# A change to a kernel

A Trainium2 kernel in raw Bass. Each change is traced through the code before it is run; then its result is given, and at the end why.

## The inputs

From the reference program:

~~~python
D_MODEL = 1024
BATCH = 1
SEQ = 256
DEPTH = 2
CTX_LEN = 256
GRID_W = 64
ROPE_BASE = 10000.0
NORM_EPS = 1e-6
LN_EPS = 1e-5
NEG_INF = -1e30
N_MOD = 9
FFN_RES = 0.5
D_FF = 2816
A_HEADS = 8
A_KV_HEADS = 2
A_HEAD_DIM = 64
A_WINDOW = 128
A_BLOCK = 128
B_CH = 512
B_KERNEL = 31
A_Q_W = A_HEADS * A_HEAD_DIM
A_KV_W = A_KV_HEADS * A_HEAD_DIM
AB_IN_W = A_Q_W + 2 * A_KV_W + 2 * B_CH
AB_OUT_W = A_Q_W + B_CH
C_HEADS = 8
C_Q_LORA = 256
C_KV_LORA = 256
C_NOPE = 128
C_ROPE = 64
C_V = 128
C_BLOCK = 128
kernel_name = "hybrid_prefix_dit_macaron_block"
_drawn_inputs = setup_inputs
def setup_inputs(seed: int = 0) -> dict:
    key = jax.random.key(seed)
    ks = jax.random.split(key, 32)
    f32 = jnp.float32
    n_even = (DEPTH + 1) // 2
    n_odd = DEPTH // 2
    def w(k, shape, fan_in, gain=1.0):
        return jax.random.normal(k, shape, f32) * (gain * fan_in ** -0.5)
    def ones_noise(k, shape):
        return 1.0 + 0.02 * jax.random.normal(k, shape, f32)
    def small(k, shape):
        return 0.02 * jax.random.normal(k, shape, f32)
    return {
        "x": jax.random.normal(ks[0], (BATCH, SEQ, D_MODEL), f32),
        "c": jax.random.normal(ks[1], (BATCH, D_MODEL), f32),
        "ctx": jax.random.normal(ks[2], (BATCH, CTX_LEN, D_MODEL), f32),
        "c_ctx": jax.random.normal(ks[3], (D_MODEL,), f32),
        "w_mod": w(ks[4], (DEPTH, D_MODEL, N_MOD * D_MODEL), D_MODEL, 0.5),
        "b_mod": small(ks[5], (DEPTH, N_MOD * D_MODEL)),
        "g_norm": ones_noise(ks[6], (DEPTH, 3, D_MODEL)),
        "ffn_w_in": w(ks[7], (DEPTH, 2, D_MODEL, 2 * D_FF), D_MODEL),
        "ffn_w_out": w(ks[8], (DEPTH, 2, D_FF, D_MODEL), D_FF),
        "ab_w_in": w(ks[9], (n_even, D_MODEL, AB_IN_W), D_MODEL),
        "a_sink": 0.5 * jax.random.normal(ks[10], (n_even, A_HEADS), f32),
        "b_w_dw": w(ks[11], (n_even, B_KERNEL, B_CH), B_KERNEL),
        "b_b_dw": small(ks[12], (n_even, B_CH)),
        "b_ln_g": ones_noise(ks[13], (n_even, B_CH)),
        "b_ln_b": small(ks[14], (n_even, B_CH)),
        "ab_w_out": w(ks[15], (n_even, AB_OUT_W, D_MODEL), AB_OUT_W),
        "c_w_dq": w(ks[16], (n_odd, D_MODEL, C_Q_LORA), D_MODEL),
        "c_g_q": ones_noise(ks[17], (n_odd, C_Q_LORA)),
        "c_w_uq": w(ks[18], (n_odd, C_Q_LORA, C_HEADS * (C_NOPE + C_ROPE)), C_Q_LORA),
        "c_w_dkv": w(ks[19], (n_odd, D_MODEL, C_KV_LORA + C_ROPE), D_MODEL),
        "c_g_kv": ones_noise(ks[20], (n_odd, C_KV_LORA)),
        "c_w_uk": w(ks[21], (n_odd, C_KV_LORA, C_HEADS * C_NOPE), C_KV_LORA),
        "c_w_uv": w(ks[22], (n_odd, C_KV_LORA, C_HEADS * C_V), C_KV_LORA),
        "c_w_o": w(ks[23], (n_odd, C_HEADS * C_V, D_MODEL), C_HEADS * C_V),
        "g_final": ones_noise(ks[24], (D_MODEL,)),
    }
def setup_inputs(seed=0):
    import zlib
    import numpy as np
    out = dict(_drawn_inputs(seed))
    spreads = {}
    factors = {'b_mod': 2.697,
     'g_norm': 8.0,
     'a_sink': 8.0,
     'b_b_dw': 28.725,
     'b_ln_g': 37.213,
     'b_ln_b': 41.964,
     'c_g_q': 8.0,
     'c_g_kv': 22.354,
     'g_final': 23.341}
    for name, (base, spread) in spreads.items():
        noise = np.random.default_rng([zlib.crc32(name.encode()), seed]).standard_normal(out[name].shape)
        drawn = base * np.exp(spread * noise) if base else spread * noise
        out[name] = __import__('jax').numpy.asarray(drawn.astype(out[name].dtype))
    for name, factor in factors.items():
        out[name] = (out[name] * factor).astype(out[name].dtype)
    return out
~~~

## The kernel

This version passes the check below. Parts that the changes do not touch are left out, as marked.

~~~python
from contextlib import ExitStack
import numpy as np
import concourse.bass as bass
from concourse import mybir
P = 128
D = 1024
DT = D // P
LAT, CTX = 256, 256
TOK = LAT + CTX
D_FF = 2816
GROUPS = (8, 8, 6)
SLAB = 2048
HALF = SLAB // 2
HEADS = 8
A_DIM, A_KV, B_CH, TAPS = 64, 2, 512, 31
CT = B_CH // P
PAD = TAPS // 2
NOPE, ROPE, C_V, LORA = 128, 64, 128, 256
N_MOD = 9
MODT = N_MOD * DT
GRID_W = 64
NORM_EPS, LN_EPS = 1e-6, 1e-5
NEG = -1e30
# ... lines 24 to 30 stand in the diff
N_SLABS = W_FFN3 + FFN_SLABS
FFN_W = (W_FFN0, W_FFN1, W_FFN2, W_FFN3)
FFN_STEPS = sum(GROUPS)
FFN_OUTS = 4 * len(GROUPS)
B_FFN = (0, FFN_OUTS + 4, 2 * FFN_OUTS + 4, 3 * FFN_OUTS + 8)
B_AB = FFN_OUTS
B_MLA = 3 * FFN_OUTS + 4
MOD_FIRST = 2 * DT
MOD_STEPS = FFN_SLABS - 4
MOD_PHASES = ((0, 1, 2, 3, 4), (0, 1, 2, 3, 4), (1,), ())
# ... lines 41 to 56 left out
V_G, V_BMOD, V_GF = 0, 48, 48 + 2 * MODT
V_BDW = V_GF + DT
# ... lines 59 to 63 left out
V_WDW = V_SINK + HEADS
N_VEC = V_WDW + CT * TAPS
C_ID, C_MASK, C_COS, C_SIN = 0, P, 3 * P, 3 * P + LAT
# ... lines 67 to 69 left out
def build(nc, tokens, cond, cond_cols, vecs, consts, wmod, wstream, out):
# ... lines 71 to 73 left out
    with ExitStack() as ctx:
        def sb(name, shape, dt=F32, where=ctx):
            return where.enter_context(nc.sbuf_tensor(name, shape, dt))
        def sem(name):
            return ctx.enter_context(nc.semaphore(name))
        xT = sb("xT", [P, DT, TOK])
        a_hi = sb("a_hi", [P, DT, TOK], F32R)
        a_lo = sb("a_lo", [P, DT, TOK], F32R)
        h_hi = sb("h_hi", [P, 8, TOK], F32R)
        h_lo = sb("h_lo", [P, 8, TOK], F32R)
        raw = sb("raw", [P, 2, SLAB])
        w_hi = sb("w_hi", [P, 2, SLAB], F32R)
        w_lo = sb("w_lo", [P, 2, SLAB], F32R)
# ... lines 87 to 99 left out
        rdiag = sb("rdiag", [P, 2, P])
# ... lines 101 to 104 left out
        vec = sb("vec", [P, N_VEC])
# ... lines 106 to 111 left out
        scale = sb("scale", [P, 6, 2, DT])
# ... lines 113 to 117 left out
        den = sb("den", [P, 32])
        esink = sb("esink", [P, 32])
        rinv = sb("rinv", [P, 32])
        rv = sb("rv", [P, 4])
        ri = sb("ri", [P, 4], I32)
        ry = sb("ry", [P, 4])
        hv = sb("hv", [P, 4])
        rt = sb("rt", [P, 4])
        with ExitStack() as turned:
            ab_pt_hi = sb("ab_pt_hi", [P, 2, 2, TOK], F32R, where=turned)
            ab_pt_lo = sb("ab_pt_lo", [P, 2, 2, TOK], F32R, where=turned)
        with ExitStack() as first:
            mring = sb("mring", [P, 4, D], where=first)
            cb = sb("cb", [P, 2, D], where=first)
            unread = sb("unread", [P, D], mybir.dt.bfloat16, where=first)
# ... lines 133 to 139 stand in the diff
        l_lo = sb("l_lo", [P, 3, TOK], F32R)
        conv = spare[:].rearrange("p (c n) -> p c n", c=CT)
        ident = cst[:, C_ID:C_ID + P]
# ... lines 143 to 150 left out
        AB_PT = [(x[:, 0], x[:, 1]) for x in (ab_pt_hi, ab_pt_lo)]
# ... lines 152 to 154 left out
        ps = [ctx.enter_context(nc.psum_tensor(f"ps{i}", [P, 512], F32)) for i in range(8)]
        OUTB = 4
        S_BANK, PT_BANK, O_BANK, NORM_BANK = (1, 4, 5), (6, 7), (0, 3), 6
        AB_S_BANK, AB_O_BANK, LN_BANK = (0, 1), 2, 3
        GLU_BANKS = ((4, 5), (6, 7), (4, 5), (4, 5))
# ... lines 160 to 166 left out
        raw_loaded = [sem(f"raw_loaded{i}") for i in range(2)]
        hi_ready = sem("hi_ready")
        lo_ready = sem("lo_ready")
        slab_done = sem("slab_done")
# ... lines 171 to 192 left out
        hhi_ready = sem("hhi_ready")
# ... lines 194 to 201 stand in the diff
        tap_add = sem("tap_add")
        step_done = sem("step_done")
        turned_done = sem("turned_done")
        rinv_ready = sem("rinv_ready")
        spread_done = sem("spread_done")
        spread_copy = sem("spread_copy")
        o_scaled = sem("o_scaled")
# ... lines 209 to 211 left out
        piece_lo = sem("piece_lo")
# ... lines 213 to 230 left out
        lat_copy = sem("lat_copy")
# ... lines 232 to 252 stand in the diff
            return slice(v * LAT, (v + 1) * LAT)
        def one_part(hi, lo, i):
# ... lines 255 to 267 stand in the diff
                n_step += 1
                MLA_SIGNAL.append((step_done, n_step))
# ... lines 270 to 314 left out
        AB_UNITS = ab_units()
        MLA_UNITS = units([(h, ((qt, 0),)) for h in range(HEADS) for qt in range(2)])
        AB_PAIRS = len(AB_UNITS) // 2
# ... lines 318 to 326 stand in the diff
            n = TOK // len(qts)
# ... lines 328 to 405 left out
        def _(pool):
# ... lines 407 to 409 left out
            def split_lo(w, slot):
                pool.wait_ge(hi_ready, w + 1)
                pool.tensor_tensor(w_lo[:, slot], raw[:, slot], w_hi[:, slot].bitcast(F32),
                                   ALU.subtract).then_inc(lo_ready, 1)
            def add_taps(first, last):
                for n in range(first, last):
                    c, tap = add_tap(n)
                    if n == 0:
                        pool.wait_ge(tap_first, 1)
                    if n == TAPS - 1:
                        pool.wait_ge(tap_first, 2)
                    pool.wait_ge(tap_prod, n + 1)
                    if n >= 1:
                        pool.wait_ge(tap_add, n)
                    pool.tensor_tensor(conv[:, c], conv[:, c], tap_slot(n), ALU.add).then_inc(tap_add, 1)
            def out_low(p):
                n = P * len(AB_UNITS[2 * p][1])
                pool.wait_ge(ot_hi, p + 1)
# ... lines 428 to 437 stand in the diff
                    add_taps(at, at + ADDS_AT[i])
                    at += ADDS_AT[i]
                if i >= 8 and i % 2 == 0:
                    out_low((i - 8) // 2)
            pool.wait_ge(lo_ready, W_MLA + 2)
# ... lines 443 to 449 left out
        def _(act):
            def split_hi(w, slot, base, i=None):
                value = 16 * (base // 2 + 1)
                act.wait_ge(raw_loaded[slot], value if i is None else i * 16 + value)
                act.activation(w_hi[:, slot], raw[:, slot], ACT.Copy).then_inc(hi_ready, 1)
# ... lines 455 to 505 left out
            def ffn(s, nt, tail):
                w, f, b = FFN_W[s], s * FFN_STEPS, B_FFN[s]
                for g, size in enumerate(GROUPS):
# ... lines 509 to 522 stand in the diff
                        continue
                    with act.Fori(0, 3, 2) as i:
                        for j in range(2):
                            act.wait_ge(slab_done, i + (w + j + 1))
                            act.wait_ge(raw_loaded[(w + j) % 2], i * 8 + 16 * ((w + j + 2) // 2 + 1))
# ... lines 528 to 588 left out
            def tap_products(first, last):
                for n in range(first, last):
                    c, tap = add_tap(n)
                    if n >= 3:
                        act.wait_ge(tap_add, n - 2)
                    act.activation(tap_slot(n).rearrange("p (v n) -> p v n", v=2), ypad[:, c, :, tap:tap + LAT],
                                   ACT.Copy, scale=vec[:, V_WDW + c * TAPS + tap:V_WDW + c * TAPS + tap + 1]) \
                       .then_inc(tap_prod, 1)
            def first_product(c, tap, bias):
                act.wait_ge(glu_done, c + 1)
                dst, src = conv[:, c].rearrange("p (v n) -> p v n", v=2), ypad[:, c, :, tap:tap + LAT]
                col = vec[:, V_WDW + c * TAPS + tap:V_WDW + c * TAPS + tap + 1]
                if bias:
                    act.activation(dst, src, ACT.Identity, bias=vec[:, V_BDW + c:V_BDW + c + 1],
                                   scale=col).then_inc(tap_first, 1)
# ... lines 604 to 610 stand in the diff
            def ab_high(j):
                bank, tile, (s, value), turn = AB_PIECES[j]
                if turn:
                    act.wait_ge(turned_done, AB_TURN[j])
                else:
                    act.wait_ge(s, value)
                act.activation(h_hi[:, tile], ps[bank][:], ACT.Copy).then_inc(piece_hi, 1)
            act.wait_ge(slab_done, w + 1)
            act.activation(v_rows, ps[1][:], ACT.Copy).then_inc(v_copy, 1)
            split_hi(G0, G0 % 2, G0)
            ab_high(0)
            act.wait_ge(slab_done, w + 2)
            ab_high(1)
# ... lines 624 to 634 stand in the diff
                    n = P * len(units[2 * p][1])
                    r0 = spread_at(p)
                    act.wait_ge(spread_done, p + 1)
                    if p >= 2:
                        act.wait_ge(o_scaled, p - 1)
                    act.activation(rspread[:, p % 2, 0:n], ps[AB_O_BANK][:, r0:r0 + n], ACT.Copy).then_inc(spread_copy, 1)
                if i < len(units):
# ... lines 642 to 645 left out
                    for b, (_, _, c0, width) in enumerate(spans(qts)):
                        col = cols[b]
                        last = act.activation(probs[:, i % 3, c0:c0 + width], ps[AB_S_BANK[i % 2]][:, c0:c0 + width],
                                              ACT.Exp, bias=nmax[:, col:col + 1], scale=A_DIM ** -0.5,
                                              accum_out=den[:, col:col + 1])
                    last.then_inc(exp_done, 1)
                    sink_cols = slice(cols[0], cols[-1] + 1, 2)
                    act.activation(esink[:, sink_cols], nmax[:, sink_cols], ACT.Exp,
                                   bias=vec[:, V_SINK + h:V_SINK + h + 1]).then_inc(sink_done, 1)
                if 2 <= i < len(units) + 2:
                    e = i - 2
                    act.wait_ge(pt_done, e + 1)
                    if e >= 4:
                        act.wait_ge(pv_done, e // 2 - 1)
                    act.activation(pt_unit(AB_PT[0], e, units[e][1]), pt_bank(e, units[e][1]),
                                   ACT.Copy).then_inc(pt_hi, 1)
                if i >= 7 and i % 2:
                    p = (i - 7) // 2
                    act.wait_ge(o_scaled, p + 1)
                    act.activation(ab_out(h_hi, p), onorm[:, p % 2, 0:P * len(units[2 * p][1])],
# ... lines 666 to 686 stand in the diff
                    at += ADDS_AT[i]
                if i in (LN_UNIT + 3, LN_UNIT + 4):
                    for c in (0, 1) if i == LN_UNIT + 3 else (2, 3):
# ... lines 690 to 692 left out
                        act.activation(sq[:, c % 2], conv[:, c], ACT.Square).then_inc(stat_sq, 1)
            def ln_emit(k):
                for dst in (full[:, k % 2], a_hi[:, 4 + k]):
                    last = act.activation(dst, xn[:, k % 2], ACT.Silu, bias=vec[:, V_LNB + k:V_LNB + k + 1],
# ... lines 697 to 703 stand in the diff
            for i, nt in ((0, LAT), (1, TOK)):
                act.wait_ge(slab_done, w + i + 1)
                for t in range(2):
                    dst = latent_copies[:, 0, t * LAT:(t + 1) * LAT] if i == 0 else latent_copies[:, 1 + t]
                    act.activation(dst, ps[2 * i + t][:, 0:nt], ACT.Copy).then_inc(lat_copy, 1)
# ... lines 709 to 741 left out
        def _(dve):
# ... lines 743 to 747 left out
            def mod_dot(slot, value, n):
                dve.wait_ge(mod_loaded[slot], value)
                dve.wait_ge(mod_first, n + 1)
                dve.tensor_tensor_reduce(unread[:], mring[:, slot], cb[:, 0], 1.0, 0.0,
                                         ALU.mult, ALU.add, stage[:, 0, slot:slot + 1]).then_inc(mod_first, 1)
                dve.tensor_tensor_reduce(mring[:, slot], mring[:, slot], cb[:, 1], 1.0, 0.0, ALU.mult, ALU.add,
                                         stage[:, 1, slot:slot + 1]).then_inc(mod_dots, 1)
# ... lines 755 to 903 left out
            def split_lo(w, slot, i=None):
                dve.wait_ge(hi_ready, w + 1 if i is None else i + (w + 1))
                dve.tensor_tensor(w_lo[:, slot], raw[:, slot], w_hi[:, slot].bitcast(F32),
                                  ALU.subtract).then_inc(lo_ready, 1)
            def ffn(s, nt, tail, n0=0, finals=()):
# ... lines 909 to 913 left out
                dve.wait_ge(lo_ready, w + 2)
                phase = 0
                for g, size in enumerate(GROUPS):
# ... lines 917 to 934 stand in the diff
                        n0 += 2 * size
                    phase += 1
                    w, f = w + size, f + size
                    if g < len(finals) and finals[g]:
                        dve.wait_ge(mod_cols, n0)
# ... lines 940 to 986 left out
            def dve_taps(first, last):
                for n in range(first, last):
                    c, tap = dve_tap(n)
                    sums, whole = tap_view(ps[LN_BANK][:]), tap_view(conv[:, c])
                    if n:
                        dve.wait_ge(conv_op, n)
                    if c == 3 and tap == OWN_TAPS:
                        dve.wait_ge(tap_add, CONV_ADDS)
                        dve.tensor_tensor(whole, sums, whole, ALU.add).then_inc(conv_op, 1)
                        continue
# ... lines 997 to 1003 stand in the diff
                        ins = dve.scalar_tensor_tensor(out=whole if tap == TAPS - 1 else sums, in0=x, scalar=col,
                                                       in1=sums, op0=ALU.mult, op1=ALU.add)
                    ins.then_inc(conv_op, 1)
# ... lines 1007 to 1015 left out
            def ab_low(j):
                bank, tile, _, _ = AB_PIECES[j]
                dve.wait_ge(piece_hi, j + 1)
                dve.tensor_tensor(h_lo[:, tile], ps[bank][:], h_hi[:, tile].bitcast(F32),
# ... lines 1020 to 1025 stand in the diff
            def attention(units, u0, factor, pt_hi_buf, pt_lo_buf, out_to):
                for i in range(len(units) + 6):
                    if i < len(units):
                        h, qts, at = units[i]
# ... lines 1030 to 1106 left out
            ab_low(2)
# ... lines 1108 to 1115 stand in the diff
                if i < len(units):
                    h, qts, cols = units[i]
# ... lines 1118 to 1125 left out
                if i == 0:
# ... lines 1127 to 1137 stand in the diff
                    e = i - 3
                    qts = units[e][1]
# ... lines 1140 to 1147 stand in the diff
                if i >= 2 and i % 2 == 0 and (i - 2) // 2 < AB_PAIRS:
                    p = (i - 2) // 2
                    b = pair_cols(p)
# ... lines 1151 to 1161 stand in the diff
                    dve.wait_ge(pv_done, p + 1)
# ... lines 1163 to 1169 left out
                    last.then_inc(o_scaled, 1)
                dve_taps(at, at + max(taps - 3, 0))
                at += max(taps - 3, 0)
# ... lines 1173 to 1178 stand in the diff
                if i in (LN_UNIT + 2, LN_UNIT + 3):
                    dve.wait_ge(ln_mean, 1)
                    for c in (0, 1) if i == LN_UNIT + 2 else (2, 3):
                        dve.scalar_tensor_tensor(out=conv[:, c], in0=ps[LN_BANK][:], scalar=-1.0 / B_CH,
                                                 in1=conv[:, c], op0=ALU.mult, op1=ALU.add).then_inc(ln_cent, 1)
# ... lines 1184 to 1190 left out
                    dve.tensor_tensor(ss[:, 0], ss[:, 0], ss[:, 1], ALU.add).then_inc(stat_add, 1)
# ... lines 1192 to 1199 stand in the diff
            dve.wait_ge(mod_cols, 2 * MODT)
# ... lines 1201 to 1227 left out
        def _(pe):
# ... lines 1229 to 1488 left out
            pe.wait_ge(act_const, 2)
# ... lines 1490 to 1521 stand in the diff
                    h, qts, _ = units[i]
                    if i == 0:
                        pe.wait_ge(piece_lo, 3)
# ... lines 1525 to 1529 left out
                    for qt, key0, c0, width in spans(qts):
                        parts = ab_chunks(h, qt, key0)
                        for n, (lhs, rhs) in enumerate(parts):
                            last = pe.matmul(bank[:, c0:c0 + width], lhs, rhs, start=n == 0, stop=n == len(parts) - 1,
                                             skip_group_check=True)
                        if qt < 2:
                            m0 = P * (1 - qt)
# ... lines 1537 to 1561 stand in the diff
                    pe.wait_ge(exp_done, e + 1)
                    if e == 0:
                        pe.wait_ge(glu_done, 2)
                    if e >= 2:
                        pe.wait_ge(pt_lo, e - 1)
                    for _, _, c0, width in spans(qts):
                        b = c0 // width
                        for k in range(width // P):
                            c = (k * len(qts) + b) * P
# ... lines 1571 to 1576 stand in the diff
                    n = len(qts) * P
# ... lines 1578 to 1600 left out
            def ab_operand(k, c):
# ... lines 1602 to 1608 stand in the diff
# ... lines 1609 to 1611 left out
            pe.wait_ge(lo_ready, w + 3)
# ... lines 1613 to 1691 left out
def _ffn_slabs(w_in, w_out):
    n = D_FF // P
    gate_up = _tiles(w_in, DT, P).reshape(2, n, P, HALF)
    w_out = _tiles(w_out, n, P)
    slabs, at = [], 0
    for size in GROUPS:
        slabs.append(gate_up[:, at:at + size].transpose(1, 2, 0, 3).reshape(size, P, SLAB))
        part = w_out[:, :, at:at + size].reshape(4, 2, P, size * P).transpose(0, 2, 1, 3).reshape(4, P, 2 * size * P)
        if part.shape[2] < SLAB:
            part = np.concatenate([part, np.zeros((4, P, SLAB - part.shape[2]), part.dtype)], axis=2)
        slabs.append(part)
        at += size
    return slabs
# ... lines 1705 to 1711 stand in the diff
                               ab_w_out[aq:]], axis=0)
# ... lines 1713 to 1720 stand in the diff
    kr = np.concatenate([c_w_dkv[:, LORA:], c_w_dkv[:, LORA:]], axis=1)
    kr = _tiles(kr, DT, P).reshape(P, HALF)
    mla = [_pairs(c_w_dq, DT), _pairs(c_w_dkv[:, :LORA], DT),
           np.concatenate([kr, uq[:, :HALF]], axis=1)[None], uq[:, HALF:][None],
# ... lines 1725 to 1731 stand in the diff
# ... lines 1732 to 1738 left out
    half = ROPE // 2
    inv = (np.float32(10000.0) ** (-np.arange(0, half, 2, dtype=np.float32) / np.float32(half))).astype(np.float32)
    row = (t // GRID_W).astype(np.float32)[:, None] * inv
    col = (t % GRID_W).astype(np.float32)[:, None] * inv
# ... lines 1743 to 1747 left out
    return np.ascontiguousarray(c, dtype=np.float32)
def kernel(x, c, ctx, c_ctx, w_mod, b_mod, g_norm, ffn_w_in, ffn_w_out, ab_w_in, a_sink, b_w_dw, b_b_dw,
# ... lines 1750 to 1753 left out
     ab_w_out, c_w_dq, c_g_q, c_w_uq, c_w_dkv, c_g_kv, c_w_uk, c_w_uv, c_w_o, g_final) = (
        np.asarray(a) for a in (x, c, ctx, c_ctx, w_mod, b_mod, g_norm, ffn_w_in, ffn_w_out, ab_w_in, a_sink, b_w_dw,
                                b_b_dw, b_ln_g, b_ln_b, ab_w_out, c_w_dq, c_g_q, c_w_uq, c_w_dkv, c_g_kv, c_w_uk,
                                c_w_uv, c_w_o, g_final))
    tokens = np.concatenate([x[0], ctx[0]], axis=0).T.reshape(DT, P, TOK).transpose(1, 0, 2)
    taps = b_w_dw[0].reshape(TAPS, CT, P).transpose(2, 1, 0).reshape(P, CT * TAPS)
# ... lines 1760 to 1762 left out
    arrays = {
# ... lines 1764 to 1768 left out
# ... lines 1769 to 1779 stand in the diff
# ... lines 1780 to 1782 left out
~~~

## The check

Each version is built for the chip and then run in the instruction-level simulator with its race detector on. The run must end, and the outputs must be finite and agree with the reference within bounds. A version can fail by a data race, a semaphore race, a deadlock, NaN or inf, wrong values, a read of memory that it has not written, or a refusal by the build. The simulator fills memory that was never written with NaN and refuses most reads of bytes that still belong to an earlier tile.

## Change 1, to the kernel above

~~~diff
--- before.py
+++ after.py
@@ -24,7 +24,7 @@
 FFN_SLABS = sum(g + 4 for g in GROUPS)
 W_FFN0 = 0
 W_AB = W_FFN0 + FFN_SLABS
-W_FFN1 = W_AB + 7 + 4
+W_FFN1 = W_AB + 9 + 4
 W_FFN2 = W_FFN1 + FFN_SLABS
 W_MLA = W_FFN2 + FFN_SLABS
 W_FFN3 = W_MLA + 6 + 4
@@ -133,7 +133,8 @@
             ypad = sb("ypad", [P, CT, 2, LAT + 2 * PAD], where=first)
             rspread = sb("rspread", [P, 2, LAT], where=first)
             onorm = sb("onorm", [P, 2, LAT], where=first)
-            rwide = sb("rwide", [P, 2, P], where=first)
+        y_hi = sb("y_hi", [P, 2, LAT + 2 * PAD], F32R)
+        y_lo = sb("y_lo", [P, 2, LAT + 2 * PAD], F32R)
         q_hi = sb("q_hi", [P, 7, TOK], F32R)
         q_lo = sb("q_lo", [P, 7, TOK], F32R)
         l_hi = sb("l_hi", [P, 3, TOK], F32R)
@@ -194,8 +195,12 @@
         hid_ready = sem("hid_ready")
         tile0_done = sem("tile0_done")
         out_free = [sem(f"out_free{i}") for i in range(2)]
+        gate_done = sem("gate_done")
         glu_sig = sem("glu_sig")
         glu_done = sem("glu_done")
+        y_hi_ready = sem("y_hi_ready")
+        y_lo_ready = sem("y_lo_ready")
+        conv_copy = sem("conv_copy")
         conv_op = sem("conv_op")
         tap_first = sem("tap_first")
         tap_prod = sem("tap_prod")
@@ -232,21 +237,20 @@
         y_ready = sem("y_ready")
         kr_zeros = sem("kr_zeros")
         stored = sem("stored")
-        OWN_TAPS = 16
+        OWN_TAPS = 12
         CONV_ADDS = 2 * (TAPS - 1) - OWN_TAPS
-        DVE_TAPS = 2 * TAPS + OWN_TAPS + 1
-        G0, G1, G2, Q23, G3 = (W_AB + 2 + n for n in range(5))
+        DVE_TAPS = TAPS + OWN_TAPS + 1
+        G0, G1, G2, G3, CA, Q23, CB = (W_AB + 2 + n for n in range(7))
         GLU_SLAB = (G0, G1, G2, G3)
-        SLAB_AT = {0: G2, 5: Q23, 10: G3}
-        TAPS_FIRST = 9
-        TAPS_AT = (4, 4, 4, 4, 3, 3, 4, 4, 4, 3, 4, 4, 4, 4, 0, 4, 4, 4, 4, 1)
-        ADDS_AT = (0, 3, 3, 3, 0, 3, 3, 3, 3, 3, 3, 3, 0, 0, 0, 3, 3, 3, 3, 2)
-        assert TAPS_FIRST + sum(TAPS_AT) == DVE_TAPS and sum(ADDS_AT) == CONV_ADDS
-        POOL_SLABS = {4: G3, 9: W_AB + 7, 14: W_AB + 8}
+        TAPS_AT = (2, 3, 4, 4, 3, 4, 4, 4, 3, 2, 1, 4, 4, 2)
+        ADDS_FIRST = 10
+        ADDS_AT = (3, 3, 3, 3, 1, 3, 3, 1, 0, 3, 3, 3, 3, 2, 2, 2)
+        assert sum(TAPS_AT) == DVE_TAPS and ADDS_FIRST + sum(ADDS_AT) == CONV_ADDS
+        POOL_SLABS = {4: CA, 8: Q23, 14: CB, 16: W_AB + 9, 20: W_AB + 10}
         def dve_tap(n):
-            return (0, n) if n < TAPS else (2, n - TAPS) if n < 2 * TAPS else (3, n - 2 * TAPS)
+            return (1, n) if n < TAPS else (3, n - TAPS)
         def add_tap(n):
-            return (1, n + 1) if n < TAPS - 1 else (3, n - (TAPS - 1) + OWN_TAPS + 1)
+            return (0, n + 1) if n < TAPS - 1 else (3, n - (TAPS - 1) + OWN_TAPS + 1)
         def tap_slot(n):
             return (ss[:, 0], ss[:, 1], tap_buf[:])[n % 3]
         def half(v):
@@ -255,13 +259,13 @@
             return [(slice(0, P), hi[:, i])], [(slice(0, P), hi[:, i], lo[:, i])]
         AB_PIECES = [(0, 4, (slab_done, W_AB + 1), True), (1, 5, (step_done, 1), False)]
         AB_PIECES += [(2 + t, t, (slab_done, W_AB + 2), True) for t in range(2)]
-        AB_PIECES += [(2 + t, t, (slab_done, Q23 + 1), True) for t in range(2, 4)]
+        AB_PIECES += [(5, 2, (step_done, 2), True), (5, 3, (slab_done, Q23 + 1), True)]
         N_AB = len(AB_PIECES)
         AB_TURN = (1, None, 2, 3, 4, 5)
         MLA_STEPS = [[("kr", 0)], [("q", 0), ("q", 1)], [("q", 2), ("q", 3)], [("q", 4), ("q", 5)]]
         MLA_STEPS += [[("kn", 2 * i), ("kn", 2 * i + 1)] for i in range(4)]
         MLA_STEPS += [[("v", 2 * i), ("v", 2 * i + 1)] for i in range(4)]
-        MLA_SIGNAL, n_step = [], 1
+        MLA_SIGNAL, n_step = [], 2
         for i in range(len(MLA_STEPS)):
             ends = {1: W_MLA + 3, 3: W_MLA + 4, 7: W_MLA + 5, 11: W_MLA + 6}.get(i)
             if ends is None:
@@ -318,9 +322,6 @@
         LN_UNIT = 20
         def spread_at(p):
             return 2 * P if len(AB_UNITS[2 * p][1]) == 1 else 0
-        def rinv_wide(p):
-            buf = (rdiag, rwide)[p % 2]
-            return buf[:, 0:len(AB_UNITS[2 * p][1])].rearrange("p b (u n) -> p b u n", u=2)
         def pair_cols(p):
             return slice(AB_UNITS[2 * p][2][0], AB_UNITS[2 * p + 1][2][-1] + 1)
         def spans(qts):
@@ -428,10 +429,15 @@
                 pool.tensor_tensor(ab_out(h_lo, p), onorm[:, p % 2, 0:n], ab_out(h_hi, p).bitcast(F32),
                                    ALU.subtract).then_inc(ot_lo, 1)
             pool.wait_ge(lo_ready, W_AB + 2)
-            for w in (G0, G1, G2, Q23):
+            for w in (G0, G1, G2):
                 split_lo(w, w % 2)
-            at = 0
+            add_taps(0, ADDS_FIRST)
+            split_lo(G3, G3 % 2)
+            at = ADDS_FIRST
             for i in range(len(AB_UNITS) + 7):
+                if i == 5:
+                    pool.wait_ge(y_hi_ready, 1)
+                    pool.tensor_tensor(y_lo[:], ypad[:, 2], y_hi[:].bitcast(F32), ALU.subtract).then_inc(y_lo_ready, 1)
                 if i in POOL_SLABS:
                     split_lo(POOL_SLABS[i], POOL_SLABS[i] % 2)
                 if i < len(ADDS_AT):
@@ -509,14 +515,14 @@
                     with act.Fori(0, size - 1, 2) as i:
                         for j in range(2):
                             act.wait_ge(slab_done, i + (w + j + 1))
-                            act.wait_ge(raw_loaded[(w + j) % 2], i * 8 + 16 * ((w + j + 2) // 2 + 1))
-                            act.activation(w_hi[:, (w + j) % 2], raw[:, (w + j) % 2],
-                                           ACT.Copy).then_inc(hi_ready, 1)
                             act.activation(sil[:, (f + j) % 2, 0:nt], ps[2 * ((f + j) % 2)][:, 0:nt],
                                            ACT.Silu).then_inc(sil_ready, 1)
                             act.wait_ge(pair_free, i + (f + j + 3))
                             act.activation(h_hi[:, ds(i + j, 1), 0:nt].rearrange("p a n -> p (a n)"),
                                            prod[:, (f + j) % 2, 0:nt], ACT.Copy).then_inc(hhi_ready, 1)
+                            act.wait_ge(raw_loaded[(w + j) % 2], i * 8 + 16 * ((w + j + 2) // 2 + 1))
+                            act.activation(w_hi[:, (w + j) % 2], raw[:, (w + j) % 2],
+                                           ACT.Copy).then_inc(hi_ready, 1)
                     w, f = w + size, f + size
                     if g == len(GROUPS) - 1:
                         tail(w, b)
@@ -604,7 +610,7 @@
                 else:
                     act.activation(dst, src, ACT.Copy, scale=col).then_inc(tap_first, 1)
             def glu_tanh(c):
-                act.wait_ge(slab_done, GLU_SLAB[c] + 1)
+                act.wait_ge(gate_done, c + 1)
                 if c:
                     act.wait_ge(glu_done, c)
                 act.activation(tanh_half, ps[GLU_BANKS[c][1]][:], ACT.Tanh, scale=0.5).then_inc(glu_sig, 1)
@@ -624,11 +630,14 @@
             ab_high(2)
             split_hi(G1, G1 % 2, G1)
             ab_high(3)
+            glu_tanh(0)
             act.wait_ge(slab_done, G0 + 1)
             split_hi(G2, G2 % 2, G2)
-            glu_tanh(0)
+            first_product(0, 0, True)
+            tap_products(0, ADDS_FIRST)
+            glu_tanh(1)
             units = AB_UNITS
-            at = 0
+            at = ADDS_FIRST
             for i in range(len(units) + 6):
                 if i >= 5 and i % 2 and (i - 5) // 2 < AB_PAIRS:
                     p = (i - 5) // 2
@@ -666,21 +675,36 @@
                                    ACT.Copy).then_inc(ot_hi, 1)
                 if i == 0:
                     act.wait_ge(slab_done, G1 + 1)
+                    split_hi(G3, G3 % 2, G3)
+                if i == 2:
+                    glu_tanh(2)
+                if i == 4:
+                    act.wait_ge(slab_done, G2 + 1)
+                    split_hi(CA, CA % 2, CA)
+                if i == 6:
+                    glu_tanh(3)
+                if i == 5:
+                    act.wait_ge(glu_done, 3)
+                    act.activation(y_hi[:], ypad[:, 2], ACT.Copy).then_inc(y_hi_ready, 1)
+                if i == 8:
+                    act.wait_ge(slab_done, G3 + 1)
                     split_hi(Q23, Q23 % 2, Q23)
-                    glu_tanh(1)
-                if i == 1:
-                    first_product(1, 0, True)
-                if i == 4:
-                    glu_tanh(2)
-                    split_hi(G3, G3 % 2, G3)
+                if i == 10:
+                    act.wait_ge(step_done, 2)
+                    ab_high(4)
+                if i == 14:
+                    act.wait_ge(slab_done, CA + 1)
+                    split_hi(CB, CB % 2, CB)
+                if i == 16:
+                    act.wait_ge(slab_done, Q23 + 1)
+                    split_hi(W_AB + 9, (W_AB + 9) % 2, W_AB + 9)
+                    ab_high(5)
+                if i == 20:
+                    act.wait_ge(slab_done, CB + 1)
+                    act.activation(conv[:, 2], ps[4][:], ACT.Identity, bias=vec[:, V_BDW + 2:V_BDW + 3],
+                                   scale=0.5).then_inc(conv_copy, 1)
+                    split_hi(W_AB + 10, (W_AB + 10) % 2, W_AB + 10)
                 if i == 9:
-                    act.wait_ge(slab_done, Q23 + 1)
-                    split_hi(W_AB + 7, (W_AB + 7) % 2, W_AB + 7)
-                    ab_high(4)
-                    ab_high(5)
-                if i == 14:
-                    glu_tanh(3)
-                    split_hi(W_AB + 8, (W_AB + 8) % 2, W_AB + 8)
                     first_product(3, OWN_TAPS, False)
                 if i < len(ADDS_AT):
                     tap_products(at, at + ADDS_AT[i])
@@ -697,7 +721,7 @@
                                           scale=vec[:, V_LNG + k:V_LNG + k + 1])
                 last.then_inc(nhi_ready, 1)
             norm_apply("ln", CT, ln_emit)
-            both_tail("ffn1", W_AB + 7, B_AB)
+            both_tail("ffn1", W_AB + 9, B_AB)
             ffn(1, TOK, lambda w, b: both_tail("ffn2", w, b))
             ffn(2, TOK, lambda w, b: both_tail("mla", w, b))
             w = W_MLA
@@ -917,18 +941,18 @@
                     with dve.Fori(0, size - 1, 2) as i:
                         for j in range(2):
                             slot = (f + j) % 2
-                            if phase in mods:
-                                mod_dot(2 * j, i * 8 + 16 * (n0 // 4 + 1), i * 2 + (n0 + 2 * j))
-                            split_lo(w + j + 2, (w + j) % 2, i)
                             dve.wait_ge(sil_ready, i + (f + j + 1))
                             dve.tensor_tensor(prod[:, slot, 0:nt], sil[:, slot, 0:nt], ps[2 * slot + 1][:, 0:nt],
                                               ALU.mult).then_inc(pair_free, 1)
                             if phase in mods:
-                                mod_dot(2 * j + 1, i * 8 + 16 * (n0 // 4 + 1), i * 2 + (n0 + 2 * j + 1))
+                                mod_dot(2 * j, i * 8 + 16 * (n0 // 4 + 1), i * 2 + (n0 + 2 * j))
                             dve.wait_ge(hhi_ready, i + (f + j + 1))
                             hi = h_hi[:, ds(i + j, 1), 0:nt].rearrange("p a n -> p (a n)").bitcast(F32)
                             lo = h_lo[:, ds(i + j, 1), 0:nt].rearrange("p a n -> p (a n)")
                             dve.tensor_tensor(lo, prod[:, slot, 0:nt], hi, ALU.subtract).then_inc(hid_ready, 1)
+                            split_lo(w + j + 2, (w + j) % 2, i)
+                            if phase in mods:
+                                mod_dot(2 * j + 1, i * 8 + 16 * (n0 // 4 + 1), i * 2 + (n0 + 2 * j + 1))
                         if phase in mods:
                             mod_store(i * 2 + n0, i * 2 + (n0 + 4))
                     if phase in mods:
@@ -997,7 +1021,7 @@
                     x, col = ypad[:, c, :, tap:tap + LAT], vec[:, V_WDW + c * TAPS + tap:V_WDW + c * TAPS + tap + 1]
                     if tap == 0:
                         dve.wait_ge(glu_done, c + 1)
-                        if c == 0:
+                        if c == 1:
                             dve.wait_ge(piece_lo, 4)
                         ins = dve.tensor_scalar(sums, x, col, vec[:, V_BDW + c:V_BDW + c + 1], ALU.mult, ALU.add)
                     else:
@@ -1020,6 +1044,7 @@
                                   ALU.subtract).then_inc(piece_lo, 1)
             def glu(c):
                 dve.wait_ge(glu_sig, c + 1)
+                dve.wait_ge(slab_done, GLU_SLAB[c] + 1)
                 dve.scalar_tensor_tensor(out=ypad[:, c, :, PAD:PAD + LAT], in0=tap_view(tanh_half), scalar=1.0,
                                          in1=tap_view(ps[GLU_BANKS[c][0]][:]), op0=ALU.add,
                                          op1=ALU.mult).then_inc(glu_done, 1)
@@ -1108,8 +1133,7 @@
             ab_turn(3)
             glu(0)
             ab_low(3)
-            at = TAPS_FIRST
-            dve_taps(0, at)
+            at = 0
             units = AB_UNITS
             for i in range(len(units) + 5):
                 taps = TAPS_AT[i] if i < len(TAPS_AT) else 0
@@ -1127,11 +1151,12 @@
                     glu(1)
                 if i == 4:
                     glu(2)
-                if i == 9:
+                if i == 8:
+                    glu(3)
+                if i == 10:
                     ab_turn(4)
+                if i == 16:
                     ab_turn(5)
-                if i == 14:
-                    glu(3)
                 dve_taps(at, at + min(taps, 1))
                 at += min(taps, 1)
                 if 3 <= i < len(units) + 3:
@@ -1140,8 +1165,9 @@
                     dve.wait_ge(pt_hi, e + 1)
                     dve.tensor_tensor(pt_unit(AB_PT[1], e, qts), pt_bank(e, qts),
                                       pt_unit(AB_PT[0], e, qts).bitcast(F32), ALU.subtract).then_inc(pt_lo, 1)
-                if i == 9:
+                if i == 10:
                     ab_low(4)
+                if i == 16:
                     ab_low(5)
                 dve_taps(at, at + max(min(taps - 1, 2), 0))
                 at += max(min(taps - 1, 2), 0)
@@ -1151,11 +1177,7 @@
                     dve.wait_ge(exp_done, 2 * p + 2)
                     dve.wait_ge(sink_done, 2 * p + 2)
                     link(dve.tensor_tensor(den[:, b], den[:, b], esink[:, b], ALU.add))
-                    if p >= 2:
-                        dve.wait_ge(spread_done, p - 1)
-                    dve.reciprocal(rinv_wide(p).rearrange("p b u n -> p (b u) n"),
-                                   den[:, b].unsqueeze(2).to_broadcast([P, 2 * len(units[2 * p][1]), A_DIM])) \
-                       .then_inc(rinv_ready, 1)
+                    dve.reciprocal(rinv[:, b], den[:, b]).then_inc(rinv_ready, 1)
                 if i >= 6 and i % 2 == 0:
                     p = (i - 6) // 2
                     n = P * len(units[2 * p][1])
@@ -1173,6 +1195,7 @@
                 if i == LN_UNIT:
                     dve.wait_ge(conv_op, DVE_TAPS)
                     dve.wait_ge(tap_add, CONV_ADDS)
+                    dve.wait_ge(conv_copy, 1)
                     link(dve.tensor_tensor(ss[:, 0], conv[:, 0], conv[:, 1], ALU.add))
                     link(dve.tensor_tensor(ss[:, 1], conv[:, 2], conv[:, 3], ALU.add))
                     dve.tensor_tensor(ss[:, 0], ss[:, 0], ss[:, 1], ALU.add).then_inc(ln_sum, 1)
@@ -1192,8 +1215,8 @@
                 if i == LN_UNIT + 6:
                     rsqrt(CALL["ln"], ps[LN_BANK][:, 0:4], 0, 1.0 / B_CH, LN_EPS)
             norm_apply("ln", LN_BANK, CT, TOK, lambda k: conv[:, k], lambda k: a_hi[:, 4 + k], lambda k: a_lo[:, 4 + k])
-            dve.wait_ge(lo_ready, W_AB + 9)
-            both_tail(1, "ffn1", W_AB + 7, B_AB)
+            dve.wait_ge(lo_ready, W_AB + 11)
+            both_tail(1, "ffn1", W_AB + 9, B_AB)
             n0 = ffn(1, TOK, lambda s, w, b: both_tail(s, "ffn2", w, b), n0, ((), (1, 0), (1, 1)))
             n0 = ffn(2, TOK, lambda s, w, b: both_tail(s, "mla", w, b), n0)
             assert n0 == 2 * MODT
@@ -1490,32 +1513,81 @@
             ffn(0, "ffn0", TOK, ffn_tail("ab"))
             w = W_AB
             head("ab", w)
-            def slab_products(slab, banks, first, last):
-                order = [(part, t, k) for part in ((0, 1), (2,)) for t in range(2) for k in range(DT)]
-                order = [(p, t, k) for part, t, k in order for p in part]
-                for n in range(first, last):
-                    part, t, k = order[n]
-                    if n == 0:
+            def slab_products(c, first, last):
+                slab = GLU_SLAB[c]
+                order = [(t, part, k) for t in (1, 0) for part in range(3) for k in range(DT)]
+                for t, part, k in order[first:last]:
+                    if (part, k) == (0, 0):
                         pe.wait_ge(hi_ready, slab + 1)
-                    if n == 4 * DT:
+                        if c >= 2:
+                            pe.wait_ge(glu_sig if t else glu_done, c if c == 3 else 1)
+                    if (part, k) == (2, 0):
                         pe.wait_ge(lo_ready, slab + 1)
                     lhs, rhs = (w_lo if part == 2 else w_hi), (a_lo if part == 1 else a_hi)
                     c0 = t * HALF + k * P
-                    ins = pe.matmul(ps[banks[t]][:], lhs[:, slab % 2, c0:c0 + P], rhs[:, k], start=part == 0 and k == 0,
+                    ins = pe.matmul(ps[GLU_BANKS[c][t]][:], lhs[:, slab % 2, c0:c0 + P], rhs[:, k],
+                                    start=part == 0 and k == 0, stop=part == 2 and k == DT - 1,
+                                    skip_group_check=True)
+                    if (part, k) == (2, DT - 1):
+                        ins.then_inc(gate_done if t else slab_done, 1)
+            def query_products(t, first, last):
+                order = [(part, k) for part in (0, 1, 2) for k in range(DT)]
+                for part, k in order[first:last]:
+                    if (part, k) == (0, 0) and t == 0:
+                        pe.wait_ge(hi_ready, Q23 + 1)
+                    if (part, k) == (2, 0) and t == 0:
+                        pe.wait_ge(lo_ready, Q23 + 1)
+                    lhs, rhs = (w_lo if part == 2 else w_hi), (a_lo if part == 1 else a_hi)
+                    c0 = t * HALF + k * P
+                    ins = pe.matmul(ps[5][:], lhs[:, Q23 % 2, c0:c0 + P], rhs[:, k], start=part == 0 and k == 0,
                                     stop=part == 2 and k == DT - 1, skip_group_check=True)
-                    if n == 6 * DT - 1:
+                    if (part, k) == (2, DT - 1):
+                        ins.then_inc(slab_done if t else step_done, 1)
+            def conv_products(slab, tap0, tap1, first, last):
+                order = [(part, tap) for part in (0, 1, 2) for tap in range(tap0, tap1)]
+                for part, tap in order[first:last]:
+                    if (part, tap) == (0, tap0):
+                        pe.wait_ge(hi_ready, slab + 1)
+                    if (part, tap) == (2, tap0):
+                        pe.wait_ge(lo_ready, slab + 1)
+                    lhs, rhs = (w_lo if part == 2 else w_hi), (y_lo if part == 1 else y_hi)
+                    c0 = (tap - tap0) * P
+                    ins = pe.matmul(ps[4][:].rearrange("p (v n) -> p v n", v=2), lhs[:, slab % 2, c0:c0 + P],
+                                    rhs[:, :, tap:tap + LAT], start=part == 0 and tap == 0,
+                                    stop=part == 2 and tap == TAPS - 1, skip_group_check=True)
+                    if (part, tap) == (2, tap1 - 1):
                         ins.then_inc(slab_done, 1)
             pe.wait_ge(v_copy, 1)
             for kt in range(4):
                 last = pe.transpose(ps[1][:, kt * P:(kt + 1) * P], v_rows[:, kt * P:(kt + 1) * P], ident)
             last.then_inc(step_done, 1)
-            slab_products(G0, GLU_BANKS[0], 0, 6 * DT)
-            slab_products(G1, GLU_BANKS[1], 0, 6 * DT)
+            slab_products(0, 0, 6 * DT)
+            slab_products(1, 0, 6 * DT)
             def ab_chunks(h, qt, k0):
                 r = slice(A_DIM * (h // 4), A_DIM * (h // 4 + 1))
                 hi, lo = [x[r, h % 4, qt * P:(qt + 1) * P] for x in (h_hi, h_lo)]
                 k_hi, k_lo = h_hi[r, 4, k0:TOK], h_lo[r, 4, k0:TOK]
                 return [(lo, k_hi), (hi, k_lo), (hi, k_hi)]
+            def projections(n):
+                i, first = n // 2, 6 * (n % 2)
+                if i < 8:
+                    slab_products(2 + i // 4, 12 * (i % 4) + first, 12 * (i % 4) + first + 6)
+                elif i < 10:
+                    if n == 16:
+                        pe.wait_ge(glu_sig, 4)
+                    query_products(0, 12 * (i - 8) + first, 12 * (i - 8) + first + 6)
+                elif i < 14:
+                    if n == 20:
+                        pe.wait_ge(glu_done, 4)
+                        pe.wait_ge(y_hi_ready, 1)
+                        pe.wait_ge(y_lo_ready, 1)
+                    conv_products(CA, 0, 16, 12 * (i - 10) + first, 12 * (i - 10) + first + 6)
+                elif i < 16:
+                    if n == 28:
+                        pe.wait_ge(piece_lo, 5)
+                    query_products(1, 12 * (i - 14) + first, 12 * (i - 14) + first + 6)
+                elif i < 20:
+                    conv_products(CB, 16, TAPS, 12 * (i - 16) + first, 12 * (i - 16) + first + 6)
             units = AB_UNITS
             for i in range(len(units) + 4):
                 if i < len(units):
@@ -1537,25 +1609,7 @@
                             last = pe.matmul(bank[:, m0:m0 + P], ident_r[:], mask_r[:, qt], start=False, stop=True,
                                              skip_group_check=True)
                     last.then_inc(scores_done, 1)
-                if i >= 5 and i % 2:
-                    p = (i - 5) // 2
-                    pe.wait_ge(rinv_ready, p + 1)
-                    if p >= 1:
-                        pe.wait_ge(o_scaled, p)
-                    cols = (rdiag, rwide)[p % 2]
-                    for b in range(len(units[2 * p][1])):
-                        c0 = spread_at(p) + b * P
-                        last = pe.matmul(ps[AB_O_BANK][:, c0:c0 + P], cols[:, b], ident, start=True, stop=True)
-                    last.then_inc(spread_done, 1)
-                for first, slab in SLAB_AT.items():
-                    if first <= i < first + 4:
-                        if i == 0:
-                            pe.wait_ge(glu_done, 1)
-                        if i == 5:
-                            pe.wait_ge(glu_done, 3)
-                        if i == 10:
-                            pe.wait_ge(piece_lo, N_AB)
-                        slab_products(slab, (4, 5), 12 * (i - first), 12 * (i - first + 1))
+                projections(2 * i)
                 if 2 <= i < len(units) + 2:
                     e = i - 2
                     qts = units[e][1]
@@ -1571,6 +1625,20 @@
                             last = pe.transpose(ps[PT_BANK[e % 2]][:, c:c + P],
                                                 probs[:, e % 3, c0 + k * P:c0 + (k + 1) * P], ident)
                     last.then_inc(pt_done, 1)
+                if i >= 5 and i % 2:
+                    p = (i - 5) // 2
+                    pe.wait_ge(rinv_ready, p + 1)
+                    if p >= 1:
+                        pe.wait_ge(o_scaled, p)
+                    for b in range(len(units[2 * p][1])):
+                        c0 = spread_at(p) + b * P
+                        for u in range(2):
+                            col = units[2 * p + u][2][b]
+                            last = pe.matmul(ps[AB_O_BANK][A_DIM * u:A_DIM * (u + 1), c0:c0 + P],
+                                             rinv[:, col:col + 1].to_broadcast([P, A_DIM]), ident,
+                                             start=True, stop=True, skip_group_check=True)
+                    last.then_inc(spread_done, 1)
+                projections(2 * i + 1)
                 if i >= 5 and i % 2:
                     p = (i - 5) // 2
                     qts = units[2 * p][1]
@@ -1602,7 +1670,7 @@
                 if k < LATE:
                     return h_hi[:, O_TILE[k], c], h_lo[:, O_TILE[k], c]
                 return a_hi[:, k, c], a_lo[:, k, c]
-            both_tail("ffn1", B_AB, W_AB + 7, DT, ab_operand, ab_inputs)
+            both_tail("ffn1", B_AB, W_AB + 9, DT, ab_operand, ab_inputs)
             ffn(1, "ffn1", TOK, ffn_tail("ffn2"))
             ffn(2, "ffn2", TOK, ffn_tail("mla"))
             w = W_MLA
@@ -1705,7 +1773,7 @@
 def _pairs(w, rows):
     t = _tiles(w, rows, P)
     return t.reshape(t.shape[0] // 2, 2, P, rows * P).transpose(0, 2, 1, 3).reshape(-1, P, 2 * rows * P)
-def _stream(ffn_w_in, ffn_w_out, ab_w_in, ab_w_out, c_w_dq, c_w_uq, c_w_dkv, c_w_uk, c_w_uv, c_w_o):
+def _stream(ffn_w_in, ffn_w_out, ab_w_in, w_dw, ab_w_out, c_w_dq, c_w_uq, c_w_dkv, c_w_uk, c_w_uv, c_w_o):
     aq, akv = HEADS * A_DIM, A_KV * A_DIM
     wq = ab_w_in[:, :aq].reshape(D, 2, 4, A_DIM).transpose(0, 2, 1, 3).reshape(D, aq)
     ab_w_out = np.concatenate([ab_w_out[:aq].reshape(2, 4, A_DIM, D).transpose(1, 0, 2, 3).reshape(aq, D),
@@ -1713,8 +1781,11 @@
     wa, wg = ab_w_in[:, aq + 2 * akv:aq + 2 * akv + B_CH], ab_w_in[:, aq + 2 * akv + B_CH:]
     wconv = np.concatenate([wa.reshape(D, CT, 1, P), wg.reshape(D, CT, 1, P)], axis=2).reshape(D, 2 * B_CH)
     half, glu = aq // 2, 2 * P
-    wab = np.concatenate([ab_w_in[:, aq:aq + 2 * akv], wq[:, :half], wconv[:, :3 * glu], wq[:, half:],
-                          wconv[:, 3 * glu:]], axis=1)
+    wab = np.concatenate([ab_w_in[:, aq:aq + 2 * akv], wq[:, :half], wconv], axis=1)
+    taps = np.zeros((P, 2 * SLAB), np.float32).reshape(P, 2 * SLAB // P, P)
+    taps[np.arange(P), :TAPS, np.arange(P)] = w_dw[:, 2 * P:3 * P].T
+    taps = taps.reshape(P, 2, SLAB).transpose(1, 0, 2)
+    ab = [_pairs(wab, DT), taps[:1], _pairs(wq[:, half:], DT), taps[1:], _pairs(ab_w_out, DT)]
     uq = c_w_uq.reshape(LORA, HEADS, NOPE + ROPE)
     uq = np.concatenate([uq[:, :, :NOPE].reshape(LORA, -1), uq[:, :, NOPE:].reshape(LORA, -1)], axis=1)
     uq = _tiles(uq, 2, P).transpose(1, 0, 2, 3).reshape(P, 3 * HALF)
@@ -1725,7 +1796,7 @@
            _tiles(c_w_uk, 2, P).transpose(1, 0, 2, 3).reshape(1, P, SLAB),
            c_w_uv.reshape(2, P, D).transpose(1, 0, 2).reshape(1, P, SLAB),
            _pairs(c_w_o, DT)]
-    slabs = (_ffn_slabs(ffn_w_in[0, 0], ffn_w_out[0, 0]) + [_pairs(wab, DT), _pairs(ab_w_out, DT)]
+    slabs = (_ffn_slabs(ffn_w_in[0, 0], ffn_w_out[0, 0]) + ab
              + _ffn_slabs(ffn_w_in[0, 1], ffn_w_out[0, 1]) + _ffn_slabs(ffn_w_in[1, 0], ffn_w_out[1, 0])
              + mla + _ffn_slabs(ffn_w_in[1, 1], ffn_w_out[1, 1]))
     return np.concatenate(slabs, axis=0)
@@ -1769,11 +1840,11 @@
         "wmod": np.concatenate([w_mod[0][:, :MOD_FIRST * P].reshape(2, 4, P, 2, DT, P).transpose(4, 0, 2, 1, 3, 5)
                                 .reshape(MOD_FIRST, P, D),
                                 w_mod.transpose(0, 2, 1).reshape(2 * MODT, P, D)[MOD_FIRST:]], axis=0),
-        "wstream": _stream(ffn_w_in, ffn_w_out, ab_w_in[0], ab_w_out[0], c_w_dq[0], c_w_uq[0], c_w_dkv[0], c_w_uk[0],
+        "wstream": _stream(ffn_w_in, ffn_w_out, ab_w_in[0], b_w_dw[0], ab_w_out[0], c_w_dq[0], c_w_uq[0], c_w_dkv[0], c_w_uk[0],
                            c_w_uv[0], c_w_o[0]),
     }
     arrays = {k: np.ascontiguousarray(a) for k, a in arrays.items()}
-    nc = bacc.Bacc("TRN2", target_bir_lowering=False, num_devices=1)
+    nc = bacc.Bacc("TRN2", target_bir_lowering=False, num_devices=1, dynamic_dma_scratch_size=8192)
     args = [nc.dram_tensor(k, a.shape, mybir.dt.from_np(a.dtype), kind="ExternalInput").ap()
             for k, a in arrays.items()]
     out = nc.dram_tensor("out", [P, DT, LAT], mybir.dt.float32, kind="ExternalOutput").ap()
~~~

### Trace

1. Hunks in order.
 - `W_FFN1 = W_AB + 9 + 4`: two more weight slabs.
 - `rwide` goes; `y_hi`, `y_lo` [P,2,286] F32R are added after the `first` block.
 - New semaphores: `gate_done`, `y_hi_ready`, `y_lo_ready`, `conv_copy`.
 - Tap tables, `add_tap`, `dve_tap`, `POOL_SLABS`: channel tile 2 leaves the tap lists.
 - `AB_PIECES`: tiles 2 and 3 both use bank 5; `n_step` starts at 2.
 - `rinv_wide` goes.
 - Pool: early `add_taps`, then `y_lo` at i=5.
 - ACT `ffn`: the split moves behind the activations.
 - ACT: `glu_tanh` waits on `gate_done`; the loop schedule is new, with `y_hi` at i=5 and the bank 4 copy at i=20.
 - DVE `ffn`: `split_lo` moves last.
 - DVE: `glu` waits on `slab_done`; `glu`, `ab_turn`, `ab_low` move; a narrow reciprocal replaces the wide one; the LN stage waits on `conv_copy`.
 - PE: `slab_products`, `query_products`, `conv_products`, `projections`; the spread matmul writes 64-row halves.
 - Host: diagonal tap slabs, new stream order, `dynamic_dma_scratch_size=8192`.

2. Does the stream match the indices? `wab` has 256 + 256 + 1024 = 1536 columns. At 256 a slab this is 6 slabs: kv, q01, G0..G3 at W_AB+0..5. Then come CA (+6), Q23 (+7), CB (+8), and four output slabs from +9. The total is 13 = 9 + 4. FFN_SLABS = 34, so W_FFN1 = 47, odd like the former 45. Slots agree: CA takes G2's slot after `slab_done, G2 + 1`, Q23 takes G3's, CB takes CA's, +9 takes Q23's, +10 takes CB's.

3. Are the tap counts right? DVE_TAPS = 31 + 12 + 1 = 44. TAPS_AT sums 2+3+4+4+3+4+4+4+3+2+1+4+4+2 = 44. CONV_ADDS = 60 - 12 = 48. ADDS_AT sums 3+3+3+3+1+3+3+1+0+3+3+3+3+2+2+2 = 38, and 10 more come first, giving 48. Both asserts hold.

4. Is the diagonal slab right? `taps[np.arange(P), :TAPS, np.arange(P)]` has shape (P, 31), which matches `w_dw[:, 2 * P:3 * P].T`. Slab 0 holds taps 0..15 and slab 1 holds 16..30 with one zero block. `conv_products(CB, 16, TAPS, ...)` has 45 entries; the last call slices 42..48 and reaches (2, 30), which increments `slab_done`. The factor 0.5 undoes tanh+1. The scaling inside `vec` is left out.

5. Banks 4 and 5. G2's gate half (bank 5) waits `glu_sig` 1 and its value half (bank 4) waits `glu_done` 1. G3 waits 3 and 3. Query tile 2 into bank 5 waits `glu_sig, 4`, the taps into bank 4 wait `glu_done, 4`, and query tile 3 waits `piece_lo, 5`, which follows `ab_low(4)`. Each new matmul group is behind the last reader of its bank.

6. Could the new ACT waits lock? Before the loop `glu_tanh(1)` needs `gate_done` 2 from PE's preamble. At ACT i=2, `gate_done` 3 comes after `slab_products(2, 0, 24)`, which ends at PE i=1. At i=6, `gate_done` 4 comes at the end of PE i=5. The tap products before the loop need Pool's adds, and Pool enters them after splitting G0, G1, G2, all of which ACT has already issued. No cycle shows in the printed waits.

7. Spread. `rinv[:, b]` has its own columns per pair, so dropping the wait on `spread_done` leaves no overwrite of unread columns. Head u's column spreads to partitions 64u..64u+63, at quadrant boundaries. Identity as the moving operand gives out[m, n] = rinv[n], the needed row. `start=True` clears only the written quadrants, and both spread halves precede the PV group of that trip.

8. The removed `pe.wait_ge(piece_lo, N_AB)` at i=10 also stood ahead of scores for tiles 2 and 3. A remaining wait may be in lines 1525 to 1529, which are left out; nothing is concluded.

9. Where do `y_hi` and `y_lo` live? The order is `with ExitStack() as turned:` holding `ab_pt_hi`, `ab_pt_lo`, which closes; then `with ExitStack() as first:` holding `mring` onward, which closes; then `y_hi`, `y_lo`, `q_hi`. A tensor is deallocated when its context exits, so all three groups start at the same base byte B.
 - `ab_pt_hi`: 2·2·512·4 = 8192 bytes, B..B+8192; `ab_pt_lo`: B+8192..B+16384.
 - `y_hi`: 2·286·4 = 2288 bytes, B..B+2288; `y_lo`: about B+2300..B+4600.
 - `mring` takes B..B+16384, `cb` the next 8192, so `ypad` is clear of both.
 Formerly `q_hi` stood at B, and the names q and l belong to the later MLA layer.

10. Is `ab_pt_hi` in use while y is live? `AB_PT` gives its halves `x[:, 0]` (B..B+4096) and `x[:, 1]`. `y_hi` lies wholly in the first half; `y_lo` covers nearly all the rest of it and about 500 bytes of the second. ACT writes `pt_unit(AB_PT[0], e, ...)` from i=2 to the end of the units, and PE's PV products read it from PE i=5. `y_hi` is written at ACT i=5 and read by `conv_products` for PE i=10..19. The lifetimes overlap fully.

11. Does some wait separate them? ACT's `y_hi` write is preceded only by `act.wait_ge(glu_done, 3)`. PE's PV of the first pairs, which reads the turned probabilities from i=5, signals `pv_done`; ACT tests it only at `if e >= 4`, that is from i=6. The i=5 write is therefore unordered with PE's first PV reads. Pool's `y_lo` write waits only `y_hi_ready` and likewise lands in bytes that ACT writes for `pt_hi` and PE reads. Later, ACT's `pt_hi` writes at i=10..19 have no wait on the tap matmuls reading `y_hi`: `pv_done` names earlier PE work. Engines are ordered only by semaphores, so these are races, and the y values are overwritten as well.

12. Remaining places. The FFN reorders keep their waits: `hid_ready` needs `hhi_ready`, issued earlier in the same ACT trip, and `split_lo` follows `hi_ready`. The LN sum waits `conv_copy, 1`, which closes the bank 4 result. The halved DMA scratch frees 8 KiB against the 4576 bytes added after `first`.

13. Weighing: schedule, indices and banks trace clean, but the new y tiles share bytes with the live `ab_pt_hi`. The unordered `y_hi` write at ACT i=5 against PE's PV reads is met first; wrong values would come only afterwards. The forecast is a data race. The doubt is the allocator's placement, which the overlay of `turned` and `first` supports.

Verdict before the run: it fails with a data race (chance of passing: 14 in 100).

### Result

The version failed with a data race.

~~~text
RaceCondition: Single-core race (core 0)
READ(ab_pt_hi) without proper synchronization with prior op WRITE(y_hi) which is Activation instruction #193, but this READ is only synchronized with Activation instructions through #188.
Prior Instruction I-1018 : ACT Activation wait:S[glu_done]>=3 out=[dt.float32r@y_hi_set:[[572, 128], [1, 572]]] in=[dt.float32@ypad_set+1144:[[2288, 128], [1, 572]], 0, 1, 0] func=ActivationFunctionType.Copy  update:S[y_hi_ready]++1
Current Instruction I-7849 :  PE Matmult wait:S[spread_copy]>=1 out=[dt.float32@ps2_set:[[512, 128], [1, 256]]] in=[dt.float32r@ab_pt_hi_set:[[2048, 128], [1, 256]], dt.float32r@h_lo_set+2560:[[4096, 128], [1, 128]]] start_tensor_calc=True stop_tensor_calc=False tile_size=(128, 128) tile_position=(0, 0) 
~~~

## Trying a fix

Steps 9 to 11 found it: instruction #193 writes `y_hi` over the half of `ab_pt_hi` that the `ps2` matmul reads, synchronized only through #188. The y tiles need bytes outside both overlays. Separately, `TAPS_AT[13]` likely deadlocks: its merge needs 48 adds, finished only at trip 15.

~~~diff
--- before.py
+++ after.py
@@ -124,4 +124,6 @@
         hv = sb("hv", [P, 4])
         rt = sb("rt", [P, 4])
+        y_hi = sb("y_hi", [P, 2, LAT + 2 * PAD], F32R)
+        y_lo = sb("y_lo", [P, 2, LAT + 2 * PAD], F32R)
         with ExitStack() as turned:
             ab_pt_hi = sb("ab_pt_hi", [P, 2, 2, TOK], F32R, where=turned)
@@ -134,6 +136,4 @@
             rspread = sb("rspread", [P, 2, LAT], where=first)
             onorm = sb("onorm", [P, 2, LAT], where=first)
-        y_hi = sb("y_hi", [P, 2, LAT + 2 * PAD], F32R)
-        y_lo = sb("y_lo", [P, 2, LAT + 2 * PAD], F32R)
         q_hi = sb("q_hi", [P, 7, TOK], F32R)
         q_lo = sb("q_lo", [P, 7, TOK], F32R)
@@ -243,5 +243,5 @@
         G0, G1, G2, G3, CA, Q23, CB = (W_AB + 2 + n for n in range(7))
         GLU_SLAB = (G0, G1, G2, G3)
-        TAPS_AT = (2, 3, 4, 4, 3, 4, 4, 4, 3, 2, 1, 4, 4, 2)
+        TAPS_AT = (2, 3, 4, 4, 3, 4, 4, 4, 3, 2, 1, 4, 4, 1, 0, 0, 1)
         ADDS_FIRST = 10
         ADDS_AT = (3, 3, 3, 3, 1, 3, 3, 1, 0, 3, 3, 3, 3, 2, 2, 2)
~~~

Held before both overlays, the y tiles share no bytes with them. The peak stays about 4600 + 40960 bytes, since the q and l group is larger than `first` at 39872. The tap sum stays 44. The merge now waits at trip 16, after the exponentials of trips 14 and 15 can run, and before the sum at `LN_UNIT`. Left-out waits for query tiles 2 and 3, and the first run of the tap matmuls, remain the risk. Chance of passing: 76 in 100.

The patched version deadlocked.

~~~text
DeadlockException: Deadlock detected!
simulate(): machine quiescent with 19 timeline(s) still parked — deadlock:
  Core 0: ACT waits for PE, PE waits for ACT.
  The program has branches, so an instruction said to be still to come may never run.
  Core 0: ACT is stuck at I-1059 (EventSemaphore, just before kernel.py:669): pt_done (Sem166) is 6 and must be >= 7. PE I-7947 (Matmult, kernel.py:1625) would add 1, but comes 10 instructions after I-7936, where PE is stuck; 33 more instructions would add to it.
  Core 0: PE is stuck at I-7936 (Matmult, kernel.py:1542): hi_ready (Sem109) i
~~~

### A second try, on top of the first

The race on `y_hi` no longer shows; the deadlock it hid does. ACT is stuck with `pt_done` at 6, needing 7: that is e = 6, trip 8. PE would supply it by the transposes of its own trip 8, but is stuck 10 instructions earlier on `hi_ready`, whose values are cut off. There `projections(16)` enters `query_products(0, 0, 6)` and waits `hi_ready, Q23 + 1`, ahead of the transposes. ACT issues that split in its `if i == 8` block, behind its `pt_done` wait. Each waits for the other. The split must be issued before ACT's trip 8 wait. Its own condition, `slab_done, G3 + 1`, comes from `projections(15)` in PE's trip 7, so the end of ACT's trip 7 serves. `CA` and `CB` are split at 4 and 14 for use at 10 and 16.

~~~diff
--- before.py
+++ after.py
@@ -687,5 +687,5 @@
                     act.wait_ge(glu_done, 3)
                     act.activation(y_hi[:], ypad[:, 2], ACT.Copy).then_inc(y_hi_ready, 1)
-                if i == 8:
+                if i == 7:
                     act.wait_ge(slab_done, G3 + 1)
                     split_hi(Q23, Q23 % 2, Q23)
~~~

PE's trip 7 up to `projections(15)` needs ACT work only from earlier trips or earlier in trip 7, so the moved wait closes no cycle. Pool still splits the slab at trip 8, before PE needs `lo_ready` at trip 9, and the slot is still guarded by `slab_done, G3 + 1`. The other new waits inside the loops name work of an earlier trip or an earlier place in it. Left-out waits and untried tap matmul values remain the doubt. Chance of passing: 79 in 100.

The patched version passed the check.

The pass confirms the three edits together, not each alone; the patched version was not run on a chip. They cure both faults met. No run reached the merge in its old place in trip 13, but printed waits close the cycle that the try called likely: DVE trip 13 needs adds from ACT trip 15, behind `pt_done` 14, whose transposes need `pt_lo` 12 from DVE trip 14. The patch gives up the early merge and the y tiles' shared bytes.

## Why change 1 failed

The race follows from two rules in the code and the messages. Tensors declared after a closed scope take that scope's bytes, and two engines' accesses to the same bytes, at least one of them a write, need a semaphore chain between them. Before the change `q_hi`, a name of the later MLA layer, stood at those bytes, so no convolution input was written there while the turned probabilities were live.

The second fault needs another rule: a wait must not need work that its signalling engine issues only after something the waiter has still to do. Before the change ACT split `Q23` in trip 0 and PE first used it in trip 5. Likewise DVE's merge of channel tile 3 stood in trip 19, the trip of the last adds, not two trips ahead of them.

A chip would be harmed by the race: the Trainium skill's architecture page says that engines run in parallel and are ordered only by semaphores, and here live probabilities are overwritten by convolution inputs (not run).

The trace in hindsight. The forecast was right. Steps 9 and 10 decided it, with step 11's finding that nothing orders the trip 5 write after the PV reads.

Step 6 is false: "No cycle shows in the printed waits". Two show. One is the deadlock on `hi_ready` and `pt_done` that the second run met. The other is the merge in DVE trip 13, which waits for all 48 adds; step 3 checked only the sums of the tables, not in which trip each count is reached. No run showed this one: the first stopped at the race, and both patched versions had the merge in trip 16. Step 13's claim that the schedule traces clean falls with step 6.

Step 11: "preceded only by" `glu_done` is false; `spread_done` 1 and `pt_done` 4 also precede, neither covering the reads. "have no wait on the tap matmuls" is false: `pt_done` covers those through `projections(2 * i)`.

Step 1: "`split_lo` moves last" is false; `mod_dot(2 * j + 1, ...)` follows it.

Step 8 rested on left-out lines. The first result settles the placement doubt.

To carry over. When a change adds tensors after closed allocation scopes, compute which closed-scope bytes they take and compare lifetimes. When it moves work into a pipelined loop, check each new or moved wait against what the signalling engine awaits before its signal, in that trip and in later ones.
